# A change to a kernel

A Trainium2 kernel in raw Bass. Each change is traced through the code before it is run; then its result is given, and at the end why.

## The inputs

From the reference program:

~~~python
D_MODEL = 1024
BATCH = 1
SEQ = 1024
DEPTH = 1
DEC_BATCH = 8
DEC_SEQ = 16
PAST_LEN = 256
CHUNK = 64
HEAD_DIM = 64
D_MIX = D_MODEL
D_FOX = D_MIX // 4
H_FOX = D_FOX // HEAD_DIM
D_BAND = D_MIX // 4
H_BAND = D_BAND // HEAD_DIM
D_LRU = D_MIX // 2
LRU_BLOCKS = 8
LRU_BW = D_LRU // LRU_BLOCKS
LRU_CONV = 4
RGLRU_C = 8.0
BAND_PREV = 8
BAND_LEN = (BAND_PREV + 1) * CHUNK
BAND_KEEP = BAND_PREV * CHUNK
REL_CLIP = 128
N_REL = REL_CLIP + CHUNK
D_FF = 3 * D_MODEL
FFN_CONV = 3
FOX_QBLOCK = 128
RMS_EPS = 1e-6
NEG_INF = -1e30
ATTN_SCALE = HEAD_DIM ** -0.5
SPLIT_SIZES = (D_FOX, D_FOX, D_FOX, H_FOX, D_LRU, D_LRU, D_BAND, D_BAND, D_BAND)
N_IN = 3 * D_FOX + H_FOX + 2 * D_LRU + 3 * D_BAND
kernel_name = 'hybrid_streaming_encoder_step'
~~~

The reference program's inputs, by name, type and shape:

~~~text
x_prompt: float32 [1, 1024, 1024]
x_sample: float32 [8, 16, 1024]
cache_fox_k: float32 [1, 8, 256, 4, 64]
cache_fox_v: float32 [1, 8, 256, 4, 64]
cache_fox_logf: float32 [1, 8, 256, 4]
cache_band_k: float32 [1, 8, 256, 4, 64]
cache_band_v: float32 [1, 8, 256, 4, 64]
state_lru_h: float32 [1, 8, 512]
state_lru_conv: float32 [1, 8, 3, 512]
state_ffn_conv: float32 [1, 8, 2, 3072]
norm_g: float32 [1, 4, 1024]
w_in: float32 [1, 1024, 2564]
b_forget: float32 [1, 4]
lru_conv_w: float32 [1, 4, 512]
lru_conv_b: float32 [1, 512]
lru_wa: float32 [1, 8, 64, 64]
lru_ba: float32 [1, 512]
lru_wx: float32 [1, 8, 64, 64]
lru_bx: float32 [1, 512]
lru_lambda: float32 [1, 512]
rel_bias: float32 [1, 4, 192]
w_out: float32 [1, 1024, 1024]
w_up: float32 [1, 1024, 6144]
ffn_conv_w: float32 [1, 3, 3072]
ffn_conv_b: float32 [1, 3072]
w_down: float32 [1, 3072, 1024]
~~~

## The kernel

This version passes the check below. Parts that the changes do not touch are left out, as marked.

~~~python
# ... lines 1 to 3 stand in the diff
F32 = mybir.dt.float32
F32R = mybir.dt.float32r
BF16 = mybir.dt.bfloat16
ALU = mybir.AluOpType
ACT = mybir.ActivationFunctionType
AX = mybir.AxisListType
P = 128
D = 1024
KD = D // P
SEQ = 1024
NPT = SEQ // P
NS, TS = 8, 16
T = SEQ + NS * TS
NT = T // P
CW = T // 3
PAST = 256
CHUNK, HD = 64, 64
H = 4
DH = H * HD
DL = 512
LT = DL // P
# ... lines 25 to 36 left out
LH = LCONV - 1
LPAD = LH + SEQ + NS * (LH + TS)
LW = LPAD - LH
FH = FCONV - 1
FPAD = FH + SEQ + NS * (FH + TS)
FW = FPAD - FH
C_FQ, C_FK, C_FV, C_FA = 0, DH, 2 * DH, 3 * DH
C_X = 3 * DH + H
C_Y = C_X + DL
C_BQ = C_Y + DL
C_BK, C_BV = C_BQ + DH, C_BQ + 2 * DH
UNITS = [("x", C_X), ("x", C_X + 256), ("y", C_Y), ("y", C_Y + 256), ("fk", C_FK), ("fv", C_FV),
# ... lines 49 to 72 stand in the diff
    def prompt(kind, order):
        return [unit((kind, 2 * hp, q), (kind, 2 * hp + 1, q)) for q in order for hp in range(H // 2)]
    def pairs_of(kind):
        return [unit((kind, 2 * u), (kind, 2 * u + 1)) for u in range(2)]
    def with_turns(turns, units):
        mixed = [x for p, turn in enumerate(turns) for x in (turn, units[p])]
# ... lines 79 to 85 left out
STEPS = attention_steps()
NSTEP = len(STEPS)
NUNIT = NSTEP // 2
REAL = [n for n, st in enumerate(STEPS) if st[0][0] != "k"]
COUNT = {n: r for r, n in enumerate(REAL)}
NREAL = len(REAL)
NOUT = NREAL // 2
KEY_TURNS = [n for n, st in enumerate(STEPS) if st[0] == "kt"]
# ... lines 94 to 101 left out
def key_blocks(step):
    if step[0] == "pf":
        return 0, step[2] + 1
    first = max(0, step[2] - 4)
# ... lines 106 to 113 stand in the diff
                lot = [(kind + "_p", t0, np_, 0)]
            else:
                lot = [(kind + "_scr", t0, 3, 0)]
                if tg == 1:
                    lot.append((kind + "_p", 4, 2, 1))
                if tg == 2:
                    lot.append((kind + "_p", 6, 2, 0))
            if tg == 2:
                lot.append((kind + "_s", 8, 1, 2))
            lots.append(lot)
    return lots
STORES = stage_stores()
def stores_until(slot, s):
    return sum(len(STORES[q]) for q in range(s + 1) if q % 2 == slot)
def bank_of(q):
    return (6 + q) % 8
class Chain:
    def __init__(self, eng, sem):
        self.eng, self.sem, self.base, self.n = eng, sem, 0, 0
    def __call__(self, ins):
        self.n += 1
        ins.then_inc(self.sem, 1)
        self.eng.wait_ge(self.sem, self.base + self.n)
def encoder_step(nc, i, o):
    with ExitStack() as ctx:
        def sb(name, shape, dt=F32, stack=ctx):
            return stack.enter_context(nc.sbuf_tensor(name, shape, dt))
        def sem(name):
            return ctx.enter_context(nc.semaphore(name))
# ... lines 143 to 147 left out
        lru_state = sb("lru_state", [P, LT, 36])
        stat = sb("stat", [P, 320])
        logf = sb("logf", [P, NT, H])
        with ExitStack() as s:
            act_hi = sb("act_hi", [P, KD, T], F32R, s)
            act_lo = sb("act_lo", [P, KD, T], F32R, s)
        with ExitStack() as s:
            kt_f = sb("kt_f", [P, 2, T], F32, s)
            kt_b = sb("kt_b", [P, 2, T], F32, s)
            v_f = sb("v_f", [P, NT, DH], F32, s)
            v_b = sb("v_b", [P, NT, DH], F32, s)
            cache_v = sb("cache_v", [P, NS, 2, DH], F32, s)
# ... lines 160 to 163 left out
        with ExitStack() as s:
            x1_back = sb("x1_back", [P, NT, D], F32, s)
            ffn_rows = sb("ffn_rows", [18, DFF], F32, s)
# ... lines 167 to 172 stand in the diff
            cache_k_low = sb("cache_k_low", [P, NS // 2, 2, DH], F32, s)
# ... lines 174 to 181 stand in the diff
            square0 = sb("square0", [P, D], F32, s)
            chan_rows = sb("chan_rows", [P, 6, P], F32, s)
        with ExitStack() as s:
            f_acc = sb("f_acc", [P, NT, D], F32, s)
            f_hi = sb("f_hi", [P, FG, T], F32R, s)
            f_lo = sb("f_lo", [P, FG, T], F32R, s)
# ... lines 188 to 190 left out
        mix = sb("mix", [P, KD, T])
        with ExitStack() as s:
            gate_w = sb("gate_w", [P, 2, LT, P], F32, s)
            xpad = sb("xpad", [P, LPAD], F32, s)
            xconv = sb("xconv", [P, LW], F32, s)
# ... lines 196 to 204 stand in the diff
            k_rows = sb("k_rows", [P, NT, DH], F32, s)
            fox_mask_s = sb("fox_mask_s", [P, SK], F32, s)
            band_bias_s = sb("band_bias_s", [P, SK], F32, s)
            upper = sb("upper", [P, SK], F32, s)
            cache_logf = sb("cache_logf", [P, 2 * NS, H], F32, s)
        with ExitStack() as s:
            wx_hi = sb("wx_hi", [P, 2048], F32R, s)
            wx_lo = sb("wx_lo", [P, 2048], F32R, s)
# ... lines 213 to 219 stand in the diff
        state_rows = probs_t[:, 1, 512:1024]
        PS = ctx.enter_context(nc.psum_tensor("PS", [P, 8, 512], F32))
        x1_dram = nc.dram_tensor("x1_scratch", [T, D], F32, kind="Internal").ap()
        cum_dram = nc.dram_tensor("cum_scratch", [H, SEQ], F32, kind="Internal").ap()
        rel_dram = nc.dram_tensor("rel_scratch", [P, H * 384], F32, kind="Internal")
        kv_dram = {k + "_scr": nc.dram_tensor(k + "_scratch", [T, DH], F32, kind="Internal").ap() for k in ("bk", "bv")}
        kv_out = {}
        for kind, name in (("fk", "fox_k"), ("fv", "fox_v"), ("bk", "band_k"), ("bv", "band_v")):
# ... lines 228 to 233 left out
        w_in = i["w_in"][0]
# ... lines 235 to 241 left out
        def lru_const(k, j):
            return chan[:, 0, k * LT + j:k * LT + j + 1]
        lam = chan[:, 0, 7 * LT:8 * LT]
        h0 = chan[:, 0, 32:64].rearrange("p (b j) -> p b j", j=LT)
        lru_hist = chan[:, 2, 0:96].rearrange("p (b k j) -> p b k j", k=LH, j=LT)
# ... lines 247 to 269 left out
        rms_ready = sem("rms_ready")
        hi_ready = sem("hi_ready")
        lo_ready = sem("lo_ready")
# ... lines 273 to 280 stand in the diff
        conv_ready = sem("conv_ready")
        decay_ready = sem("decay_ready")
        root_ready = sem("root_ready")
        lru_done = sem("lru_done")
        lam_exp = sem("lam_exp")
# ... lines 286 to 295 stand in the diff
        logf_ready = sem("logf_ready")
        logf_turned = sem("logf_turned")
        cum_ready = sem("cum_ready")
# ... lines 299 to 351 left out
        R_OUT = 2 * NU
# ... lines 353 to 358 left out
        def ring(r, tiles, spare):
            assert COUNT[FIRST["pb"]] % 4 == 0
            s = r % 4
            if r < COUNT[FIRST["pb"]]:
                return (tiles[:, 0, :], tiles[:, 1, :], raw[:, spare, :], gains[:, spare, :])[s]
# ... lines 364 to 368 left out
        def probs_t_of(r):
            return ring(r, probs_t, 1)
        def turned_x(t):
            b0 = 6 - 2 * (t % 2)
            return PS[:, b0:b0 + 2, :].rearrange("p b (k c) -> p (b k) c", c=P)
        block = ctx.enter_context(nc.Block())
        @block.sync
        def _(sp):
            for t in range(3):
                sp.dma_start(x_in[:, t, :], rows_of(xp, xs, t)).then_inc(x_loaded[t], 16)
                if t == 0:
                    sp.dma_start(gains[:, 0, :], i["norm_g"][0, 0:1, :].to_broadcast([P, D]))\
                      .then_inc(gain_loaded, 16)
            def load_half(r, dst, src):
                if r >= 2:
                    sp.wait_ge(w_lo_ready, r - 1)
                sp.dma_start(dst, src).then_inc(raw_loaded[r % 2], 16)
# ... lines 386 to 393 stand in the diff
                sp.wait_ge(y_ready, t - 2)
# ... lines 395 to 403 stand in the diff
                if q == 0:
                    sp.wait_ge(probs_turned, COUNT[LAST["sf"]] + 1)
                    sp.wait_ge(att_out, outputs_until(LAST["sf"]))
                load_half(r, raw[:, r % 2, :].rearrange("p (k c) -> p k c", k=2),
                          w_out[k0 * P:(k0 + 2) * P, h * 512:(h + 1) * 512].rearrange("(k p) c -> p k c", p=P))
            sp.wait_ge(probs_turned, NREAL)
            sp.wait_ge(att_out, NOUT)
            for g in range(2):
                sp.dma_start(gains[:, g, :], i["norm_g"][0, 1 + g:2 + g, :].to_broadcast([P, D]))\
                  .then_inc(gain2_loaded, 16)
            def load_group_half(g, r0, k):
                sp.wait_ge(w_lo_ready, r0 + k - 1)
                if k < 2 * FG:
                    sp.dma_start(raw[:, k % 2, :].rearrange("p (k c) -> p k c", k=KD),
                                 w_up[:, bass.ds(g * (FG * P) + (k % 2 * DFF + k // 2 * P), P)]
                                 .rearrange("(k p) c -> p k c", p=P)).then_inc(raw_loaded[k % 2], 16)
                else:
                    sp.dma_start(raw[:, k % 2, :], w_down[bass.ds(g * (FG * P) + (k - 2 * FG) * P, P), :])\
# ... lines 422 to 424 left out
            for t in range(NT):
                if t == 0:
                    sp.wait_ge(att_out_used, NOUT)
                else:
                    sp.wait_ge(x1_ready, t)
                sp.dma_start(x_res[:, :], rows_of(xp, xs, t)).then_inc(res_loaded, 16)
            for k in range(2, 6):
                load_group_half(0, R_FFN, k)
            with sp.Fori(1, NG) as g:
                for k in range(6):
                    load_group_half(g, g * 6 + R_FFN, k)
            sp.wait_ge(y2_ready, NT)
            sp.dma_start(gains[:, 0, :], i["norm_g"][0, 3:4, :].to_broadcast([P, D])).then_inc(gain3_loaded, 16)
            sp.wait_ge(x1_stored, 16 * NT)
            sp.wait_ge(val_done, FT)
            sp.dma_start(x1_back[:, :, :], x1_dram.rearrange("(c p) d -> p c d", p=P)).then_inc(x1_loaded, 16)
            for t in range(NT):
                sp.wait_ge(y_final, t + 1)
                sp.dma_start(rows_of(yp, ys, t), f_acc[:, t, :]).then_inc(y_stored, 16)
            sp.wait_ge(y_stored, 16 * NT)
        @block.gpsimd
        def _(pool):
# ... lines 447 to 476 left out
            for s, lot in enumerate(STORES):
                pool.wait_ge(out_used, KV_OUTS[s] + 1)
                for name, t0, n, c in lot:
                    dst = kv_dram.get(name)
                    if dst is None:
                        dst = kv_out[name]
                    row0 = t0 - (4 if name in ("bk_p", "bv_p") else 0)
                    row0 = 0 if name.endswith("_s") else row0
                    pool.dma_start(tile_rows(dst, row0, n), stage[:, s % 2, c:c + n, :])\
                        .then_inc(stage_stored[s % 2], 16)
            last = len(STORES) - 1
            for q in range(2):
                pool.wait_ge(stage_stored[q], 16 * stores_until(q, last))
            pool.wait_ge(lru_done, LT)
# ... lines 491 to 509 left out
            pool.dma_start(o["fox_logf_s"].rearrange("l b s h -> (l b s) h"), logf[:, NPT, :]).then_inc(stored, 16)
# ... lines 511 to 513 left out
            pool.wait_ge(out_done, last_output(NU - 2) + 1)
            pool.dma_start(cum_b[:, :, :], cum_dram.rearrange("(a h) c -> a h c", a=1).to_broadcast([P, H, SEQ]))\
                .then_inc(cum_loaded, 16)
            pool.wait_ge(out_done, NO)
# ... lines 518 to 542 left out
            def load_cache_k(name):
                src = i[name][0].rearrange("b (k p) h d -> p b k (h d)", p=P)
                for half, dst in enumerate((cache_k_low, cache_k_high)):
                    pool.dma_start(dst[:, :, :, :], src[:, 4 * half:4 * half + 4]).then_inc(cache_k_loaded, 16)
            def load_cache_v(name):
                src = i[name][0].rearrange("b (k p) h d -> p b k (h d)", p=P)
                for half in range(2):
                    pool.dma_start(cache_v[:, 4 * half:4 * half + 4, :, :], src[:, 4 * half:4 * half + 4])\
# ... lines 551 to 566 left out
            for t in range(NT):
                pool.wait_ge(f_normed, t + 1)
                pool.tensor_tensor(f_acc[:, t, :], f_acc[:, t, :], x1_back[:, t, :], ALU.add).then_inc(y_final, 1)
# ... lines 570 to 574 left out
        def _(act):
            step = Chain(act, act_step)
            def norm_hi(t):
                act.wait_ge(x_turned, t + 1)
# ... lines 579 to 587 stand in the diff
                act.wait_ge(x_loaded[t % 3], 16 * (t // 3 + 1))
                step(act.activation(square0[:, :], x_in[:, t % 3, :], ACT.Square,
                                    accum_out=stat[:, SS0 + t:SS0 + t + 1]))
                act.activation(stat[:, RM0 + t:RM0 + t + 1], stat[:, SS0 + t:SS0 + t + 1], ACT.Sqrt,
# ... lines 592 to 594 left out
                if t in FIRST_SPLITS:
                    split_unit_half(0, FIRST_SPLITS.index(t))
            norm_hi(NT - 1)
            def split_unit(u):
                if u >= 3:
                    act.wait_ge(out_done, last_output(u - 3) + 1)
                for half in range(2):
# ... lines 602 to 610 stand in the diff
                    act.wait_ge(out_done, n + 1)
                    act.activation(mix[:, MIX_OF_X[j], :].rearrange("p (b c) -> p b c", b=3), banks[:, :, 0:CW],
                                   ACT.Copy).then_inc(out_used, 1)
                    if j == 0:
                        act.wait_ge(chan_turned, 1)
                        act.activation(chan[:, 0:4, :].rearrange("p s c -> p (s c)"), PS[:, 6, :], ACT.Copy)\
                           .then_inc(chan_ready, 1)
                        act.activation(chan[:, 4:6, :].rearrange("p s c -> p (s c)"), PS[:, 7, 0:256], ACT.Copy)\
                           .then_inc(chan_ready, 1)
                        act.wait_ge(lam_exp, 1)
                        act.activation(stat[:, TMP + LT:TMP + 2 * LT], stat[:, TMP:TMP + LT], ACT.Exp, scale=-1.0)\
                           .then_inc(lam_exp_ready, 1)
                elif kind == "y":
                    act.wait_ge(out_done, n + 1)
                    act.activation(mix[:, 2 + j, :].rearrange("p (b c) -> p b c", b=3), banks[:, :, 0:CW],
                                   ACT.Gelu_apprx_tanh).then_inc(out_used, 1)
                elif kind in ("gate_r", "gate_i"):
                    if kind == "gate_r" and j >= 1:
                        act.wait_ge(lru_done, j)
                    act.wait_ge(out_done, n + 1)
                    if kind == "gate_r" and j == 0:
                        act.wait_ge(chan_ready, 2)
                    g = 0 if kind == "gate_r" else 1
                    act.activation((gate_r, gate_i)[g][:, :].rearrange("p (b c) -> p b c", b=3),
                                   banks[:, :, 0:LW // 3], ACT.Sigmoid, bias=lru_const(5 + g, j)).then_inc(out_used, 1)
                    if g:
                        act.wait_ge(out_used, n + 1)
                        if j == 0:
                            act.wait_ge(lam_ready, 2)
                        step(act.activation(xpad[:, 0:LW], gate_r[:, :], ACT.Tanh, scale=stat[:, SP4 + j:SP4 + j + 1]))
                        act.activation(gate_r[:, :], gate_r[:, :], ACT.Exp, scale=stat[:, SP8 + j:SP8 + j + 1])\
# ... lines 642 to 652 stand in the diff
                    act.activation(mix[:, (0 if kind == "fq" else 6) + j, :].rearrange("p (b c) -> p b c", b=3),
                                   banks[:, :, 0:CW], ACT.Copy, scale=QS).then_inc(out_used, 1)
                    if kind == "fq" and j == 0:
                        act.wait_ge(state_turned, 1)
                        act.activation(state_rows[0:36, :], PS[0:36, 7, :], ACT.Copy).then_inc(rows_ready, 1)
# ... lines 658 to 670 stand in the diff
            def turned_back(r):
                n = REAL[r]
                act.wait_ge(probs_turned, r + 1)
                if r >= 4:
# ... lines 675 to 677 left out
                if r == 2:
                    act.wait_ge(w_lo_ready, 2 * NU)
                w = 3 * P if STEPS[n][0][0] == "s" else widths(n)
                act.activation(probs_t_of(r)[:, 0:w], PS[:, 4:6, :].rearrange("p b c -> p (b c)")[:, 0:w], ACT.Copy)\
# ... lines 682 to 688 left out
            def out_split(q):
                if q == 0:
                    act.wait_ge(att_out, outputs_until(LAST["sb"]))
                split_hi(R_OUT + q, w_hi[:, q // 2, (q % 2) * 1024:(q % 2 + 1) * 1024])
            assert not is_real(0) and not is_real(1)
            for m in range(NUNIT):
# ... lines 695 to 702 left out
                if m in OUT_SPLITS:
                    out_split(OUT_SPLITS.index(m))
            act.wait_ge(att_out_used, NOUT)
            def mix_hi(t):
                act.activation(act_hi[:, :, t * P:(t + 1) * P], mix[:, :, t * P:(t + 1) * P], ACT.Copy)\
                   .then_inc(hi_ready, 1)
            mix_hi(0)
            for q in (6, 7):
                split_hi(R_OUT + q, wx_hi[:, (q - 6) * 1024:(q - 5) * 1024])
            for t in range(1, MIX_AHEAD):
                mix_hi(t)
            def split_group_half(q, k):
                act.wait_ge(raw_loaded[k % 2], q)
                act.activation(w_hi[:, k // 2, (k % 2) * 1024:(k % 2 + 1) * 1024], raw[:, k % 2, :], ACT.Copy)\
                   .then_inc(w_hi_ready, 1)
            def landed(g, k):
                return (g * 3 + (R_FFN // 2 + k // 2 + 1)) * 16
            def h2_half(t):
                act.wait_ge(y2_turned, t + 1)
                act.activation(act_hi[:, :, t * P:(t + 1) * P],
                               PS[:, 4:6, :].rearrange("p b (k c) -> p (b k) c", c=P), ACT.Copy).then_inc(h2_hi, 1)
# ... lines 724 to 749 left out
            def ffn_tile(j, c):
# ... lines 751 to 753 left out
                act.activation(gate_pad[:, FH:FH + 2 * CW].rearrange("p (b c) -> p b c", b=2), PS[:, 0:2, 0:CW],
                               ACT.Copy)
                act.activation(gate_pad[:, FH + 2 * CW:FH + SEQ], PS[:, 2, 0:SEQ - 2 * CW], ACT.Copy)
                act.activation(gate_pad[:, FH + SEQ:].rearrange("p (b c) -> p b c", b=NS)[:, :, FH:],
                               PS[:, 2, SEQ - 2 * CW:CW].rearrange("p (b c) -> p b c", b=NS), ACT.Copy)\
# ... lines 759 to 761 left out
            def ffn_hi(j, c):
                act.wait_ge(f_ready, j + 1)
                act.activation(f_hi[:, c, :], gate_pad[:, FH:FH + T], ACT.Copy).then_inc(f_hi_ready, 1)
            def ffn_group(g, more):
                for c in range(FG):
                    ffn_tile(g * FG + c, c)
                    ffn_hi(g * FG + c, c)
                    if more:
                        act.wait_ge(val_done, g * FG + (c + 1))
                        for half in range(2):
                            split_group_half(landed(g + 1, 2 * c + half), 2 * c + half)
# ... lines 773 to 779 left out
            def state_rows_out(c):
                act.wait_ge(ffn_turned, c + 1)
                act.activation(ffn_rows[:, c * 512:(c + 1) * 512], PS[0:18, bank_of(8 + c), :], ACT.Copy)\
# ... lines 783 to 793 left out
        def _(dve):
            step = Chain(dve, dve_step)
            def subtract(out, a, hi):
                return dve.tensor_tensor(out, a, hi.bitcast(F32), ALU.subtract)
            def softplus_of_minus(out, z, e, n, tmp):
                q, q2, s = (stat[:, tmp + k * n:tmp + (k + 1) * n] for k in range(3))
                step(dve.tensor_scalar(q, e, 2.0, None, ALU.add))
# ... lines 801 to 804 left out
                for k in (15, 13, 11, 9, 7, 5, 3):
                    step(dve.scalar_tensor_tensor(s, s, 1.0 / k, q2, ALU.add, ALU.mult))
                step(dve.scalar_tensor_tensor(s, s, 1.0, q, ALU.add, ALU.mult))
                step(dve.tensor_scalar(q, z, -1.0, 0.0, ALU.mult, ALU.max))
                return dve.scalar_tensor_tensor(out, s, 2.0, q, ALU.mult, ALU.add)
            def norm_lo(t):
                dve.wait_ge(hi_ready, t + 1)
                cols = slice(t * P, (t + 1) * P)
# ... lines 813 to 822 stand in the diff
                dve.wait_ge(rms_ready, t + 1)
                step(dve.reciprocal(stat[:, RR0 + t:RR0 + t + 1], stat[:, RM0 + t:RM0 + t + 1]))
                if t >= 2:
# ... lines 826 to 830 left out
                if t in FIRST_SPLITS:
                    split_unit_half(0, FIRST_SPLITS.index(t))
            norm_lo(NT - 1)
            def split_unit(u):
                for half in range(2):
                    split_unit_half(u, half)
            pitch = LH + TS
            def lru_conv(j):
                x = mix[:, MIX_OF_X[j], :]
                dve.wait_ge(out_used, OUTS.index(("x", j // 2, j)) + 1)
# ... lines 841 to 843 left out
                news = x[:, SEQ:T].rearrange("p (b c) -> p b c", b=NS)
# ... lines 845 to 848 left out
                step(dve.tensor_scalar(xconv[:, :], xpad[:, 0:LW], lru_const(0, j), lru_const(4, j), ALU.mult, ALU.add))
                for k in range(1, LCONV):
                    ins = dve.scalar_tensor_tensor(xconv[:, :], xpad[:, k:k + LW], lru_const(k, j), xconv[:, :],
                                                   ALU.mult, ALU.add)
                    if k < LCONV - 1:
                        step(ins)
                ins.then_inc(conv_ready, 1)
            def lru_scan(j):
                dve.wait_ge(decay_ready, j + 1)
                step(dve.tensor_tensor(gate_i[:, :], gate_i[:, :], xconv[:, :], ALU.mult))
                step(dve.scalar_tensor_tensor(gate_i[:, :], gate_r[:, :], 1.0, gate_i[:, :], ALU.add, ALU.mult))
                dve.wait_ge(root_ready, j + 1)
                step(dve.tensor_tensor(gate_i[:, :], gate_i[:, :], xpad[:, 0:LW], ALU.mult))
                starts = slice(SEQ + LH - 1, SEQ + LH - 1 + pitch * (NS - 1) + 1, pitch)
                dve.memset(gate_r[:, starts], 0.0)
                step(dve.tensor_copy(gate_i[:, starts], h0[:, :, j]))
                step(dve.tensor_tensor_scan(xconv[:, :], gate_r[:, :], gate_i[:, :], 0.0, ALU.mult, ALU.add))
                first = SEQ + LH
                y = mix[:, 2 + j, :]
                dve.wait_ge(out_used, OUTS.index(("y", 2 + j // 2, j)) + 1)
                dve.tensor_tensor(y[:, 0:SEQ], y[:, 0:SEQ], xconv[:, 0:SEQ], ALU.mult)
                ys_ = y[:, SEQ:T].rearrange("p (b c) -> p b c", b=NS)
                last = first + (NS - 1) * pitch
                dve.tensor_tensor(ys_[:, 0:NS - 1, :], ys_[:, 0:NS - 1, :],
                                  xconv[:, first:last].rearrange("p (b c) -> p b c", c=pitch)[:, :, 0:TS], ALU.mult)
                dve.tensor_tensor(ys_[:, NS - 1, :], ys_[:, NS - 1, :], xconv[:, last:last + TS], ALU.mult)
                dve.tensor_copy(lru_state[:, j, 0:1], xconv[:, SEQ - 1:SEQ])
# ... lines 876 to 883 stand in the diff
            step(softplus_of_minus(stat[:, SP4:SP4 + LT], lam, stat[:, TMP + LT:TMP + 2 * LT], LT, TMP + 2 * LT))
            dve.tensor_scalar(stat[:, SP8:SP8 + LT], stat[:, SP4:SP4 + LT], -8.0, None, ALU.mult).then_inc(lam_ready, 1)
            dve.wait_ge(lam_ready, 1)
            dve.tensor_scalar(stat[:, SP4:SP4 + LT], stat[:, SP4:SP4 + LT], 4.0, None, ALU.mult).then_inc(lam_ready, 1)
            lru_conv(0)
            split_unit(3)
            split_unit(4)
            for j in range(LT):
                lru_scan(j)
                if j < LT - 1:
                    split_unit(5 + j)
                    lru_conv(j + 1)
            for u in range(8, NU):
# ... lines 897 to 906 stand in the diff
            dve.tensor_scalar(logf[:, :, :].rearrange("p t h -> p (t h)"), az, -1.0, None, ALU.mult)\
               .then_inc(logf_ready, 1)
            step(dve.memset(one_rows, 1.0))
            dve.wait_ge(logf_turned, 1)
            dve.tensor_tensor_scan(cum_rows, one_rows, PS[0:H, 6:8, :].rearrange("p b c -> p (b c)"), 0.0,
                                   ALU.mult, ALU.add).then_inc(cum_ready, 1)
            def spread_queries(tile0):
                dve.wait_ge(q_blocks_zero, 1)
                for h in range(H):
                    t, rows = h // 2, slice(64 * (h % 2), 64 * (h % 2) + 64)
                    last = dve.tensor_copy(q_blocks[rows, :, t, TS * h:TS * (h + 1)],
                                           mix[rows, tile0 + t, SEQ:T].rearrange("p (b c) -> p b c", b=NS))
                last.then_inc(q_blocks_ready, 1)
            def new_frames_mask():
# ... lines 921 to 926 left out
                step(dve.tensor_reduce(fox_mask_s[:, PAST:SK], future.rearrange("p g c -> p c g"), AX.X, ALU.add))
            def forget_rows():
                blk = stat[:, BLK:BLK + NS]
                new = logf[:, NPT, :].rearrange("p (h a) -> p h a", a=1).to_broadcast([P, H, TS])
# ... lines 931 to 952 left out
            def take_scores(n):
# ... lines 954 to 960 left out
                if st[0][0] == "k":
                    kt = kt_f if st[0] == "kf" else kt_b
                    cols, w = (slice(0, SEQ), SEQ) if st[1] < 2 else (slice(SEQ, T), P)
                    dve.tensor_copy(kt[:, st[1] % 2, cols], src[:, 0:w]).then_inc(scores_used, 1)
# ... lines 965 to 983 left out
            def normalise(r):
# ... lines 985 to 990 left out
                if st[0][0] == "s":
                    for b2 in range(2):
                        rows, c0 = slice(64 * b2, 64 * b2 + 64), 512 + TS * (2 * st[1] + b2)
# ... lines 994 to 999 left out
            def take_output(v):
                st, bank = STEPS[REAL[2 * v]], 6 + v % 2
                dve.wait_ge(att_out, v + 1)
                if st[0][0] == "s":
                    tile0 = 0 if st[0] == "sf" else 6
                    c0 = SEQ + 2 * TS * st[1]
# ... lines 1006 to 1018 left out
            for m in range(NUNIT):
# ... lines 1020 to 1037 left out
                if m in OUT_SPLITS:
                    q = OUT_SPLITS.index(m)
                    cols = slice((q % 2) * 1024, (q % 2 + 1) * 1024)
                    split_lo(R_OUT + q, w_hi[:, q // 2, cols], w_lo[:, q // 2, cols])
            take_output(NOUT - 1)
            def mix_lo(t):
                cols = slice(t * P, (t + 1) * P)
                dve.wait_ge(hi_ready, NT + t + 1)
                subtract(act_lo[:, :, cols], mix[:, :, cols], act_hi[:, :, cols]).then_inc(lo_ready, 1)
            mix_lo(0)
            for q in (6, 7):
                half = slice((q - 6) * 1024, (q - 5) * 1024)
# ... lines 1050 to 1053 left out
            def split_group_half(r, k):
                cols = slice((k % 2) * 1024, (k % 2 + 1) * 1024)
                dve.wait_ge(w_hi_ready, r + 1)
                subtract(w_lo[:, k // 2, cols], raw[:, k % 2, :], w_hi[:, k // 2, cols]).then_inc(w_lo_ready, 1)
            def h2_lo_half(t):
                cols = slice(t * P, (t + 1) * P)
# ... lines 1060 to 1062 left out
            for t in range(NT):
# ... lines 1064 to 1075 left out
                dve.tensor_tensor(x1[:, :], x1[:, :], x_res[:, :], ALU.add).then_inc(x1_ready, 1)
# ... lines 1077 to 1091 left out
            def ffn_tile(j, c):
# ... lines 1093 to 1103 left out
                dve.scalar_tensor_tensor(gate_conv[:, :], gate_pad[:, 2:2 + FW], ffn_const[:, bass.ds(j + 2 * FT, 1)],
                                         gate_conv[:, :], ALU.mult, ALU.add).then_inc(fconv_ready, 1)
# ... lines 1106 to 1111 left out
                first = SEQ + FH
# ... lines 1113 to 1116 left out
                dve.tensor_tensor(gate_pad[:, FH + T - TS:FH + T], PS[:, 5, CW - TS:CW],
                                  gate_conv[:, FW - TS:FW], ALU.mult).then_inc(f_ready, 1)
                dve.wait_ge(f_hi_ready, j + 1)
                subtract(f_lo[:, c, :], gate_pad[:, FH:FH + T], f_hi[:, c, :]).then_inc(f_lo_ready, 1)
            def add_output(g, q):
                dve.wait_ge(down_done, g * 18 + (q + 1))
                acc = f_acc[:, q // 2, (q % 2) * 512:(q % 2 + 1) * 512]
                dve.tensor_tensor(acc, acc, PS[:, bank_of(q), :], ALU.add).then_inc(added, 1)
            def ffn_tiles(g, more):
                for c in range(FG):
                    ffn_tile(g * FG + c, c)
                    if more:
                        for half in range(2):
                            split_group_half(g * 6 + (R_FFN + 6 + 2 * c + half), 2 * c + half)
# ... lines 1131 to 1156 left out
        def _(pe):
            bank_cols = lambda b, w: PS[:, b, 0:w]
            def turn(out, in_, rows=P):
                return pe.transpose(out, in_, ident[0:rows, 0:rows])
            acts = (act_hi, act_lo)
            def channels_out(banks, w, width=P, chunks=range(3)):
                for n, (wp, ap) in enumerate(((0, 0), (0, 1), (1, 0))):
                    for k in range(KD):
                        for c in chunks:
                            last = pe.matmul(PS[0:width, banks + c, 0:CW], w(wp, k),
                                             acts[ap][:, k, c * CW:(c + 1) * CW],
                                             start=(n == 0 and k == 0), stop=(n == 2 and k == KD - 1))
                return last
            pe.wait_ge(consts_ready, 2)
            def turn_x(t):
                pe.wait_ge(y_ready, t + 1)
                if t >= 2:
                    pe.wait_ge(lo_ready, t - 1)
                for k in range(KD):
                    last = turn(turned_x(t)[:, k, :], y_in[:, t % 2, k * P:(k + 1) * P])
                last.then_inc(x_turned, 1)
            def first_output(j, c, last):
                pe.wait_ge(w_lo_ready, 2)
                pe.wait_ge(lo_ready, 3 * (c + 1))
                w0 = [w[:, 0, :].rearrange("p (k c) -> p k c", k=KD) for w in (w_hi, w_lo)]
                ins = channels_out(3 * j, lambda part, k: w0[part][:, k, j * P:(j + 1) * P], chunks=[c])
                if last:
                    ins.then_inc(out_done, 1)
            for t in range(4):
                turn_x(t)
            first_output(0, 0, False)
# ... lines 1188 to 1198 left out
            pe.wait_ge(chan_loaded, 16 * 12)
            for s in range(6):
                last = turn(PS[:, 6 + s // 4, (s % 4) * P:(s % 4 + 1) * P], chan_rows[:, s, :])
            last.then_inc(chan_turned, 1)
            first_output(1, 2, True)
            seen = {0}
            w_units = [w[:, 0, :].rearrange("p (k c) -> p k c", k=KD) for w in (w_hi, w_lo)]
            for n, (kind, u, j) in enumerate(OUTS):
                if n < 2:
                    continue
                b0 = 3 * (n % 2)
                if n >= 2:
                    pe.wait_ge(out_used, n - 1)
# ... lines 1212 to 1218 stand in the diff
                    for m, (ap, wp) in enumerate(((0, 0), (0, 1), (1, 0))):
# ... lines 1220 to 1243 stand in the diff
                if (kind, j) == ("fq", 1):
                    pe.wait_ge(rows_ready, 1)
                    pe.wait_ge(logf_ready, 1)
                    for t in range(NPT):
                        last = turn(PS[0:H, 6 + t // 4, (t % 4) * P:(t % 4 + 1) * P], logf[:, t, :])
                    last.then_inc(logf_turned, 1)
            def turn_keys(n):
# ... lines 1251 to 1259 left out
                if st[0] == "kt":
                    cached = cache_k_low if st[1] < 2 else cache_k_high
                    for b2 in range(2):
                        for t in range(2):
                            for k in range(2):
                                c0 = (2 * t + k) * P
                                last = turn(PS[:, 2 * s + b2, c0:c0 + P],
                                            cached[:, 2 * (st[1] % 2) + b2, k, t * P:(t + 1) * P])
                else:
                    t = st[1] % 2
                    for b, c in enumerate(range(NPT) if st[1] < 2 else [NPT]):
                        last = turn(PS[:, 2 * s + b // 4, (b % 4) * P:(b % 4 + 1) * P],
                                    k_rows[:, c, t * P:(t + 1) * P])
                last.then_inc(scores_ready, 1)
            def prompt_scores(m):
# ... lines 1275 to 1277 left out
                k0, nk = key_blocks(STEPS[2 * m])
# ... lines 1279 to 1285 left out
                for b, n_b in chunks:
                    masked = fox and b == len(chunks) - 1
                    c0 = (k0 + 4 * b) * P
                    for s in range(2):
                        rows = slice(64 * s, 64 * s + 64)
                        last = pe.matmul(PS[:, 2 * s + b, 0:n_b * P], mix[rows, tile, q * P:(q + 1) * P],
                                         kt[rows, t, c0:c0 + n_b * P], start=not masked, stop=True,
# ... lines 1293 to 1295 left out
            def sample_scores(n):
# ... lines 1297 to 1318 left out
                for t in range(2):
                    for b2 in range(2):
                        b = 2 * p + b2
                        c0 = SEQ + TS * b
# ... lines 1323 to 1355 left out
            def values(v):
# ... lines 1357 to 1370 left out
                if st[0][0] == "p":
                    vals = v_f if st[0] == "pf" else v_b
                    k0, nk = key_blocks(st)
# ... lines 1374 to 1379 left out
                else:
                    new = v_f if st[0] == "sf" else v_b
                    for s in range(2):
                        turned = probs_t_of(2 * v + s)
                        for t in range(2):
                            for b2 in range(2):
                                b = 2 * (st[1] + s) + b2
                                c0 = 256 * s + (2 * t + b2) * 64
# ... lines 1388 to 1393 left out
            pe.wait_ge(out_used, NO)
# ... lines 1395 to 1419 left out
            pe.wait_ge(w_lo_ready, R_OUT + 4)
            for t in range(NT):
# ... lines 1422 to 1424 left out
                for h in range(2):
                    if t == 0 and h == 1:
                        pe.wait_ge(w_lo_ready, R_OUT + 8)
# ... lines 1428 to 1441 left out
            pe.wait_ge(w_lo_ready, R_FFN + 1)
# ... lines 1443 to 1445 left out
            pe.wait_ge(w_lo_ready, R_FFN + 2)
# ... lines 1447 to 1450 left out
            def down(g, q, ks):
                t, cols = q // 2, slice((q % 2) * 512, (q % 2 + 1) * 512)
# ... lines 1453 to 1464 left out
            def ffn_group(g, tiles, is_last):
                for c in tiles:
                    j = g * FG + c
                    for half in range(2):
                        pe.wait_ge(w_lo_ready, g * 6 + (R_FFN + 2 * c + half + 1))
                        if c == 0:
                            pe.wait_ge(added, g * 18 + (13, 16)[half])
                        else:
                            pe.wait_ge((gate_evac, f_ready)[half], j)
                        up_product(c, half, range(3)).then_inc((gate_done, val_done)[half], 1)
                pe.wait_ge(w_lo_ready, g * 6 + (R_FFN + 6))
# ... lines 1476 to 1513 left out
def kernel(**inputs):
# ... lines 1515 to 1518 left out
    arrays, ins, outs = {}, {}, {}
    for name in _NAMES:
        a = np.ascontiguousarray(inputs[name])
        arrays[f"in_{name}"] = a
        ins[name] = nc.dram_tensor(f"in_{name}", a.shape, mybir.dt.from_np(a.dtype), kind="ExternalInput").ap()
    for name, shape in _OUTPUTS:
        outs[name] = nc.dram_tensor(f"out_{name}", shape, F32, kind="ExternalOutput").ap()
# ... lines 1526 to 1528 left out
~~~

## The check

Each version is built for the chip and then run in the instruction-level simulator with its race detector on. The run must end, and the outputs must be finite and agree with the reference within bounds. A version can fail by a data race, a semaphore race, a deadlock, NaN or inf, wrong values, a read of memory that it has not written, or a refusal by the build. The simulator fills memory that was never written with NaN and refuses most reads of bytes that still belong to an earlier tile. The race detector takes semaphore waits and drains, with what follows from them, as order. Queue order serves between TensorE's matmuls and transposes, except in the row-tile case below; on another engine it does not order a compute instruction's write after an earlier compute instruction's read, whatever the distance. It also counts as data races, when nothing orders them, two engines on one PSUM bank and 32-partition quadrant, reads included; two matmuls from different row tiles of one tiling mode into one bank and quadrant; and two Pool instructions in which different Q7 cores both read or both write the same 16 partitions, the cores being counted from each operand's start partition. A wait on an engine's compute instruction covers its earlier compute instructions. Most reads of SBUF or PSUM bytes last written under another tensor's name are refused, padding included.

## Change 1, to the kernel above

~~~diff
--- before.py
+++ after.py
@@ -1,3 +1,4 @@
+import itertools
 from contextlib import ExitStack
 import concourse.bass as bass
 from concourse import mybir
@@ -49,24 +50,31 @@
          ("bk", C_BK), ("bv", C_BV), ("fq", C_FQ), ("bq", C_BQ)]
 KV = ("fk", "fv", "bk", "bv")
 NU = len(UNITS)
+FV = 5
+FVW = DH + H
+def unit_half(w, u, half):
+    n = KD // 2 * (FVW if u == FV else DH)
+    return w[:, 2048 * (u % 3) + half * n:2048 * (u % 3) + (half + 1) * n]
+def unit_of(w, u):
+    width = FVW if u == FV else DH
+    return w[:, 2048 * (u % 3):2048 * (u % 3) + KD * width].rearrange("p (k c) -> p k c", k=KD)
 MIX_OF_X = [0, 1, 6, 7]
 def projection_outputs():
     outs = []
     for u, (kind, _) in enumerate(UNITS):
         first = {"x": 2 * u, "y": 2 * (u - 2)}.get(kind, 0)
-        outs += [(kind, u, first + c) for c in range(3 if kind in KV else 2)]
+        if kind != "bk":
+            outs += [(kind, u, first + c) for c in range(3 if kind in KV else 2)]
     for j, after in enumerate(GATES_AFTER):
         at = outs.index(after) + 1
         outs[at:at] = [("gate_r", None, j), ("gate_i", None, j)]
-    at = outs.index(("bv", 7, 2)) + 1
-    outs[at:at] = [("fa", None, 0)]
     return outs
 GATES_AFTER = [("y", 2, 0), ("y", 3, 3), ("fk", 4, 2), ("fv", 5, 2)]
 OUTS = projection_outputs()
 NO = len(OUTS)
-KV_OUTS = [n for n, out in enumerate(OUTS) if out[0] in KV]
+KV_OUTS = [n for n, out in enumerate(OUTS) if out[0] in KV for _ in range(2 if out[0] == "bv" else 1)]
 def last_output(u):
-    return max(n for n, o in enumerate(OUTS) if o[1] == u)
+    return max(n for n, o in enumerate(OUTS) if o[1] == (7 if u == 6 else u))
 def attention_steps():
     def unit(a, b):
         return [a, b]
@@ -106,8 +114,8 @@
     return first, step[2] - first + 1
 def stage_stores():
     lots = []
-    for kind in KV:
-        for tg in range(3):
+    for kinds in (("fk",), ("fv",), ("bk", "bv")):
+        for tg, kind in itertools.product(range(3), kinds):
             t0 = 3 * tg
             np_ = 3 if tg < 2 else 2
             if kind[0] == "f":
@@ -167,6 +175,10 @@
             square3 = sb("square3", [P, D], F32, s)
         sb("region_a", [P, 2 * KD * T])
         with ExitStack() as s:
+            w_hi_all = sb("w_hi_all", [P, 3 * 2048 + 32], F32R, s)
+            sb("w_gap", [P, 96], F32, s)
+            w_lo_all = sb("w_lo_all", [P, 3 * 2048 + 32], F32R, s)
+        with ExitStack() as s:
             w_hi = sb("w_hi", [P, 3, 2048], F32R, s)
             w_lo = sb("w_lo", [P, 3, 2048], F32R, s)
         with ExitStack() as s:
@@ -174,8 +186,11 @@
             cum_b = sb("cum_b", [P, H, SEQ], F32, s)
             kt_s = sb("kt_s", [P, NS, 2, PAST], F32, s)
             cache_k_high = sb("cache_k_high", [P, NS // 2, 2, DH], F32, s)
-        sb("region_w", [P, 2 * 3 * 2048])
-        raw = sb("raw", [P, 2, 1024])
+        sb("region_w", [P, 2 * 3 * 2048 + 224])
+        raw_all = sb("raw", [P, 2 * 1040])
+        raw = raw_all[:, 16:16 + 2048].rearrange("p (s c) -> p s c", s=2)
+        def raw_half(r):
+            return raw_all[:, 1040 * (r % 2):1040 * (r % 2 + 1)] if r // 2 == FV else raw[:, r % 2, :]
         with ExitStack() as s:
             x_in = sb("x_in", [P, 3, D], F32, s)
             y_in = sb("y_in", [P, 2, D], F32, s)
@@ -196,9 +211,6 @@
             gate_r = sb("gate_r", [P, LW], F32, s)
             gate_i = sb("gate_i", [P, LW], F32, s)
             stage = sb("stage", [P, 2, 3, DH], F32, s)
-            fa_raw = sb("fa_raw", [P, KD, H], F32, s)
-            fa_hi = sb("fa_hi", [P, KD, H], F32R, s)
-            fa_lo = sb("fa_lo", [P, KD, H], F32R, s)
         with ExitStack() as s:
             probs = sb("probs", [P, 2, 1024], F32, s)
             probs_t = sb("probs_t", [P, 2, 1024], F32, s)
@@ -213,7 +225,6 @@
             x_res = sb("x_res", [P, D], F32, s)
             x1 = sb("x1", [P, D], F32, s)
             y2 = sb("y2", [P, D], F32, s)
-        fa_rows = probs_t[0:H, :, :].rearrange("p a b -> p (a b)")[:, 0:T]
         cum_rows = probs[0:H, 0, 0:SEQ]
         one_rows = probs[0:H, 1, 0:SEQ]
         rel_rows = k_rows[:, 0:6, :].rearrange("p a b -> p (a b)").rearrange("p (h c) -> p h c", h=H)
@@ -273,8 +284,6 @@
         raw_loaded = [sem("raw_loaded0"), sem("raw_loaded1")]
         w_hi_ready = sem("w_hi_ready")
         w_lo_ready = sem("w_lo_ready")
-        fa_loaded = sem("fa_loaded")
-        fa_split = sem("fa_split")
         gate_w_loaded = sem("gate_w_loaded")
         out_done = sem("out_done")
         out_used = sem("out_used")
@@ -286,10 +295,8 @@
         lam_ready = sem("lam_ready")
         stage_stored = [sem("stage_stored0"), sem("stage_stored1")]
         att_tables = sem("att_tables")
-        fa_turned = sem("fa_turned")
         fa_arg_ready = sem("fa_arg_ready")
         fa_exp_ready = sem("fa_exp_ready")
-        fa_ready = sem("fa_ready")
         eps_ready = sem("eps_ready")
         lam_exp_ready = sem("lam_exp_ready")
         y_stored = sem("y_stored")
@@ -386,8 +393,9 @@
             def load_in(r):
                 c0 = UNITS[r // 2][1]
                 k0 = 4 * (r % 2)
-                load_half(r, raw[:, r % 2, :].rearrange("p (k c) -> p k c", k=4),
-                          w_in[k0 * P:(k0 + 4) * P, c0:c0 + 256].rearrange("(k p) c -> p k c", p=P))
+                width = FVW if r // 2 == FV else DH
+                load_half(r, raw_half(r).rearrange("p (k c) -> p k c", k=4),
+                          w_in[k0 * P:(k0 + 4) * P, c0:c0 + width].rearrange("(k p) c -> p k c", p=P))
             load_in(0)
             load_in(1)
             for t in range(3, NT):
@@ -395,9 +403,6 @@
                 sp.dma_start(x_in[:, t % 3, :], rows_of(xp, xs, t)).then_inc(x_loaded[t % 3], 16)
             for r in range(2, 2 * NU):
                 load_in(r)
-                if r == 4:
-                    sp.dma_start(fa_raw[:, :, :], w_in[:, C_FA:C_FA + H].rearrange("(k p) c -> p k c", p=P))\
-                      .then_inc(fa_loaded, 16)
             for q in range(8):
                 r = R_OUT + q
                 h, k0 = q // 4, 2 * (q % 4)
@@ -579,9 +584,9 @@
                 act.activation(act_hi[:, :, t * P:(t + 1) * P], turned_x(t), ACT.Copy).then_inc(hi_ready, 1)
             def split_hi(r, dst):
                 act.wait_ge(raw_loaded[r % 2], 16 * (r // 2 + 1))
-                act.activation(dst, raw[:, r % 2, :], ACT.Copy).then_inc(w_hi_ready, 1)
+                act.activation(dst, raw_half(r), ACT.Copy).then_inc(w_hi_ready, 1)
             def split_unit_half(u, half):
-                split_hi(2 * u + half, w_hi[:, u % 3, half * 1024:(half + 1) * 1024])
+                split_hi(2 * u + half, unit_half(w_hi_all, u, half))
             act.wait_ge(eps_ready, 1)
             act.activation(stat[:, TMP:TMP + 1], stat[:, EPSC:EPSC + 1], ACT.Sqrt)
             for t in range(NT):
@@ -602,9 +607,7 @@
                     split_unit_half(u, half)
             for u in range(1, 3):
                 split_unit(u)
-            act.wait_ge(fa_loaded, 16)
-            act.activation(fa_hi[:, :, :], fa_raw[:, :, :], ACT.Copy).then_inc(fa_split, 1)
-            staged = 0
+            staged, pending = 0, []
             for n, (kind, u, j) in enumerate(OUTS):
                 banks = PS[:, 3 * (n % 2):3 * (n % 2) + 3, :]
                 if kind == "x":
@@ -642,11 +645,15 @@
                            .then_inc(decay_ready, 1)
                         act.activation(xpad[:, 0:LW], xpad[:, 0:LW], ACT.Sqrt).then_inc(root_ready, 1)
                 elif kind in KV:
-                    if staged >= 2:
-                        act.wait_ge(stage_stored[staged % 2], 16 * stores_until(staged % 2, staged - 2))
                     act.wait_ge(out_done, n + 1)
-                    act.activation(stage[:, staged % 2, :, :], banks[:, :, 0:DH], ACT.Copy).then_inc(out_used, 1)
-                    staged += 1
+                    for part in range(2 if kind == "bv" else 1):
+                        if staged >= 2:
+                            act.wait_ge(stage_stored[staged % 2], 16 * stores_until(staged % 2, staged - 2))
+                        ins = act.activation(stage[:, staged % 2, :, :], banks[:, :, DH * part:DH * (part + 1)], ACT.Copy)
+                        staged += 1
+                    if kind == "fv":
+                        ins = act.activation(logf[:, 3 * j:3 * j + 3, :], banks[:, :, DH:FVW], ACT.Copy)
+                    ins.then_inc(out_used, 1)
                 elif kind in ("fq", "bq"):
                     act.wait_ge(conv_ready, LT)
                     act.wait_ge(out_done, n + 1)
@@ -658,13 +665,13 @@
                         act.wait_ge(fa_arg_ready, 1)
                         act.activation(stat[:, TMP + 72:TMP + 108], stat[:, TMP + 36:TMP + 72], ACT.Exp, scale=-1.0)\
                            .then_inc(fa_exp_ready, 1)
-                elif kind == "fa":
-                    act.wait_ge(lru_done, LT)
-                    act.wait_ge(out_done, n + 1)
-                    act.activation(fa_rows.rearrange("p (b c) -> p b c", b=3), banks[0:H, :, 0:CW], ACT.Copy)\
-                       .then_inc(out_used, 1)
-                if u is not None and n == last_output(u) and u + 3 < NU:
-                    split_unit(u + 3)
+                for v in ((6, 7) if u == 7 else (u,)):
+                    if v is not None and n == last_output(v) and v + 3 < NU:
+                        pending.append(v + 3)
+                if n + 1 == NO or OUTS[n + 1][0] not in ("gate_r", "gate_i"):
+                    for v in pending:
+                        split_unit(v)
+                    pending = []
             def widths(n):
                 st = STEPS[n]
                 return SK if st[0][0] == "s" else P * key_blocks(st)[1]
@@ -813,10 +820,9 @@
                 subtract(act_lo[:, :, cols], turned_x(t), act_hi[:, :, cols]).then_inc(lo_ready, 1)
             def split_lo(r, hi, lo):
                 dve.wait_ge(w_hi_ready, r + 1)
-                subtract(lo, raw[:, r % 2, :], hi).then_inc(w_lo_ready, 1)
+                subtract(lo, raw_half(r), hi).then_inc(w_lo_ready, 1)
             def split_unit_half(u, half):
-                cols = slice(half * 1024, (half + 1) * 1024)
-                split_lo(2 * u + half, w_hi[:, u % 3, cols], w_lo[:, u % 3, cols])
+                split_lo(2 * u + half, unit_half(w_hi_all, u, half), unit_half(w_lo_all, u, half))
             dve.memset(stat[:, EPSC:EPSC + 1], EPS).then_inc(eps_ready, 1)
             dve.wait_ge(gain_loaded, 16)
             for t in range(NT):
@@ -876,8 +882,6 @@
                 dve.tensor_copy(lru_state[:, j, 1:9], xconv[:, first + TS - 1:last + TS:pitch]).then_inc(lru_done, 1)
             for u in range(1, 3):
                 split_unit(u)
-            dve.wait_ge(fa_split, 1)
-            subtract(fa_lo[:, :, :], fa_raw[:, :, :], fa_hi[:, :, :]).then_inc(fa_ready, 1)
             dve.wait_ge(chan_ready, 2)
             dve.scalar_tensor_tensor(stat[:, TMP:TMP + LT], lam, -1.0, lam, ALU.mult, ALU.max).then_inc(lam_exp, 1)
             dve.wait_ge(lam_exp_ready, 1)
@@ -897,10 +901,10 @@
                 split_unit(u)
             z, az, e = (stat[:, TMP + 36 * k:TMP + 36 * (k + 1)] for k in range(3))
             dve.wait_ge(bf_loaded, 16)
-            dve.wait_ge(fa_turned, 1)
+            dve.wait_ge(out_used, OUTS.index(("fv", FV, 2)) + 1)
             bf = stat[:, BF_:BF_ + H].rearrange("p (a h) -> p a h", a=1).to_broadcast([P, NT, H])
             step(dve.tensor_tensor(z.rearrange("p (t h) -> p t h", h=H),
-                                   PS[:, 6, 0:NT * H].rearrange("p (t h) -> p t h", h=H), bf, ALU.add))
+                                   logf[:, :, :], bf, ALU.add))
             dve.scalar_tensor_tensor(az, z, -1.0, z, ALU.mult, ALU.max).then_inc(fa_arg_ready, 1)
             dve.wait_ge(fa_exp_ready, 1)
             step(softplus_of_minus(az, z, e, 36, TMP + 36 * 3))
@@ -1212,7 +1216,9 @@
                 if u is not None and u not in seen:
                     seen.add(u)
                     pe.wait_ge(w_lo_ready, 2 * u + 2)
-                    w_units = [w[:, u % 3, :].rearrange("p (k c) -> p k c", k=KD) for w in (w_hi, w_lo)]
+                    w_units = [unit_of(w, u) for w in (w_hi_all, w_lo_all)]
+                    if kind == "bv":
+                        w_units = [w[:, 0:4096].rearrange("p (s k c) -> p k s c", s=2, k=KD) for w in (w_hi_all, w_lo_all)]
                 if kind in ("x", "y", "fq", "bq"):
                     last = channels_out(b0, lambda part, k: w_units[part][:, k, (j % 2) * P:(j % 2 + 1) * P])
                 elif kind in KV:
@@ -1220,24 +1226,19 @@
                         for k in range(KD):
                             for c in range(3):
                                 t = 3 * j + c
-                                last = pe.matmul(bank_cols(b0 + c, DH), acts[ap][:, k, t * P:(t + 1) * P],
-                                                 w_units[wp][:, k, :], start=(m == 0 and k == 0),
-                                                 stop=(m == 2 and k == KD - 1))
+                                width = {"fk": DH, "fv": FVW, "bv": 2 * DH}[kind]
+                                moving = w_units[wp][:, k, :, :] if kind == "bv" else w_units[wp][:, k, :]
+                                last = pe.matmul(bank_cols(b0 + c, width), acts[ap][:, k, t * P:(t + 1) * P],
+                                                 moving, start=(m == 0 and k == 0), stop=(m == 2 and k == KD - 1))
                 elif kind in ("gate_r", "gate_i"):
                     pe.wait_ge(conv_ready, j + 1)
                     pe.wait_ge(gate_w_loaded, 64)
                     for c in range(3):
                         last = pe.matmul(bank_cols(b0 + c, LW // 3), gate_w[:, int(kind == "gate_i"), j, :],
                                          xconv[:, c * (LW // 3):(c + 1) * (LW // 3)], start=True, stop=True)
-                else:
-                    pe.wait_ge(fa_ready, 1)
-                    last = channels_out(b0, lambda part, k: (fa_hi, fa_lo)[part][:, k, :], H)
                 last.then_inc(out_done, 1)
                 if (kind, j) == ("fq", 0):
-                    pe.wait_ge(out_used, OUTS.index(("fa", None, 0)) + 1)
-                    for t in range(NT):
-                        last = turn(PS[:, 6, t * H:(t + 1) * H], fa_rows[:, t * P:(t + 1) * P], H)
-                    last.then_inc(fa_turned, 1)
+                    pe.wait_ge(lru_done, LT)
                     for k in range(LT):
                         last = turn(PS[0:36, 7, k * P:(k + 1) * P], lru_state[:, k, :])
                     last.then_inc(state_turned, 1)
~~~

### Trace

1. The hunks in order.
- Import of `itertools`.
- `FV`, `FVW`, `unit_half`, `unit_of`: unit 5 becomes 260 columns wide. The "bk" and "fa" outputs leave OUTS, and `KV_OUTS` and `last_output` change.
- `stage_stores`: bk and bv lots interleave.
- New tensors `w_hi_all`, `w_gap`, `w_lo_all` overlay `w_hi`, `w_lo`. `region_w` grows, and `raw` becomes a view of `raw_all` with `raw_half`.
- `fa_raw`, `fa_hi`, `fa_lo`, `fa_rows` and the semaphores fa_loaded, fa_split, fa_turned, fa_ready go.
- SP: `load_in` takes 260 columns for unit 5, and the fa load goes.
- ACT: splits write `w_hi_all`; KV evacuation handles two parts for bv and writes logf for fv; `pending` delays splits past gates.
- DVE: splits write `w_lo_all`, and `z` comes from logf instead of PSUM bank 6.
- PE: `w_units` comes from the `_all` tensors, bv uses a 512-wide moving operand, and the fa product and its turns go.

2. Unit geometry. Unit 5 starts at C_FV = 512 and C_FA = 768, so 260 columns are fv plus fa. `unit_half` gives n = 4 * 260 = 1040; slot 2 starts at 4096, so the halves are 4096:5136 and 5136:6176, and 6176 = 3 * 2048 + 32, the tensor's width. Other units keep 1024 per half. `raw` is columns 16:2064, halves 16:1040 and 1040:2064; `raw_half(10)` is 0:1040 and `raw_half(11)` is 1040:2080. The two halves never overlap, and all are one tensor's name.

3. Output order. OUTS now runs x 0,1 (u 0), x 2,3 (u 1), y 0, gates 0, y 1, y 2, y 3, gates 1, fk x3, gates 2, fv x3, gates 3, bv x3, fq, bq. KV_OUTS has 3 + 3 + 6 = 12 entries and STORES has 3 + 3 + 6 = 12 lots, bk before bv in each tg. ACT's part 0 is `banks[:, :, 0:256]`, from w slot 6 % 3 = 0 (bk), and part 1 is from slot 7 % 3 = 1 (bv). The view `w[:, 0:4096]` as `(s k c)` agrees with that. `pe.wait_ge(w_lo_ready, 2 * u + 2)` is 16 for u = 7, covering units 6 and 7.

4. Can the delayed splits deadlock? Unit 5 follows `("y", 2, 1)`, whose next output is y, so it splits at once. Unit 6 is due at `("y", 3, 3)` and is held until gate_i 1; DVE takes unit 6 after `lru_scan(1)`, which needs gate_i 1 first. Unit 7 is held past gates 2, and DVE takes it after `lru_scan(2)`. Unit 8 is held past gates 3, and DVE takes it after all scans. Unit 9 comes at the last bv, where `last_output(6)` equals `last_output(7)`. In each case ACT's held split comes before what PE needs it for. No cycle appears in the printed lines.

5. Stage reuse for bv. Part 1 waits `stage_stored[staged % 2]` for the lot staged two earlier. Pool issues lots s by `out_used >= KV_OUTS[s] + 1`; the lots awaited belong to earlier outputs, whose `out_used` has been raised. For the third bv, staged 10 and 11 wait for lots 8 and 9, both from the second. That closes. `out_used` rides the last ACT instruction, so the wait covers the earlier ones.

6. Removed waits. `pe.wait_ge(lru_done, LT)` now stands before turning `lru_state`, replacing the order that came through "fa" on ACT. DVE waits `out_used` for `("fv", FV, 2)`, and logf columns 0:9 are written in three j parts by then. The later in-place logf write follows steps of the same chain.

7. Space in the weight overlay. `w_hi_all` is 6176 * 4 = 24704 bytes, `w_gap` 384, `w_lo_all` 24704, total 49792. `region_w` is (12288 + 224) * 4 = 50048 bytes, so it covers them. Relative to the region, `w_hi` is 0:24576 and `w_lo` is 24576:49152, while `w_lo_all` starts at 24704 + 384 = 25088. So `w_lo` and `w_lo_all` do not start at one place: they are 512 bytes apart, if the allocator packs tensors end to end; whatever padding it adds, the names differ.

8. Who still reads `w_hi` and `w_lo`? After the attention, `out_split` writes `w_hi[:, q // 2, ...]` and DVE `w_lo` under the same names, then the FFN does the same. Those close. In the projection, the writers are now only `unit_half(w_hi_all, u, half)` and `unit_half(w_lo_all, u, half)`. In PE, the diff replaces the `w_units` line inside the OUTS loop. Does every projection reader follow?

9. `first_output` is printed in the kernel and no hunk touches it:
`w0 = [w[:, 0, :].rearrange("p (k c) -> p k c", k=KD) for w in (w_hi, w_lo)]`.
It waits `w_lo_ready >= 2` and `lo_ready >= 3 * (c + 1)`. The first call is `first_output(0, 0, False)` after `turn_x(3)`. By then ACT has written `w_hi_all[:, 0:2048]` and DVE `w_lo_all[:, 0:2048]`, as `split_unit_half(0, ...)` now directs. The first matmul (wp = 0, k = 0) reads `w_hi[:, 0, 0:128]`, bytes 0:512 of the region, last written under `w_hi_all`. No instruction has written `w_hi` yet: its first writer is `out_split(0)`, far later. The check refuses such a read.

10. The second pass (wp = 1, k = 0, j = 0) reads `w_lo[:, 0, 0:128]`, bytes 24576:25088. Those are `w_hi_all`'s tail, 24576:24704, which unit 5 fills only later, and `w_gap`, which nothing ever writes. Even without the name rule these bytes are unwritten and hold NaN. Past them, every `w_lo` column would be displaced by 128 floats. So the fault is met on every schedule.

11. The line `w_units = [w[:, 0, :]... for w in (w_hi, w_lo)]` before the loop also survives, but OUTS[2] is `("x", 1, 2)`, u = 1 not in `seen`, so it is replaced before use. Harmless.

12. Build legality. The bv moving operand is [P, 2, 256] into a [P, 512] bank: 512 fp32, one bank, which the Trainium skill's PSUM page allows as the limit for one matmul. fv's 260 columns fit too. Whether the builder objects to a 3-D moving operand against a 2-D output is not stated by the Trainium skill. It remains a small risk.

13. Weighing. The certain fault is `first_output` reading `w_hi` and `w_lo` after the split moved to `w_hi_all` and `w_lo_all`; it is met at the first projection matmul, before anything in steps 3 to 6. Semaphores order the accesses, so it should not show as a race. A refusal by the build over the bv operand's shape would come earlier, but nothing printed supports it. The forecast is a refused read of unwritten bytes or of another tensor's bytes.

Verdict before the run: it reads memory that it has not written, or goes out of bounds (chance of passing: 3 in 100).

### Result

The version read memory that it had not written, or went out of bounds.

~~~text
RuntimeError: Attempt to read data for sbuf tensor w_hi (id: 32) accessed memory that's potentially conflicting with
  - w_hi_all (line 148, 
~~~

## Trying a fix

Steps 9 and 10 found this fault. The message refuses a read of `w_hi` (id 32) whose bytes belong to `w_hi_all`, then is cut: that is `first_output`, which still builds `w0` from `w_hi` and `w_lo`. It must take both unit 0 parts from the `_all` tensors, as must the surviving initial `w_units`.

~~~diff
--- before.py
+++ after.py
@@ -1183,5 +1183,5 @@
                 pe.wait_ge(w_lo_ready, 2)
                 pe.wait_ge(lo_ready, 3 * (c + 1))
-                w0 = [w[:, 0, :].rearrange("p (k c) -> p k c", k=KD) for w in (w_hi, w_lo)]
+                w0 = [unit_of(w, 0) for w in (w_hi_all, w_lo_all)]
                 ins = channels_out(3 * j, lambda part, k: w0[part][:, k, j * P:(j + 1) * P], chunks=[c])
                 if last:
@@ -1207,5 +1207,5 @@
             first_output(1, 2, True)
             seen = {0}
-            w_units = [w[:, 0, :].rearrange("p (k c) -> p k c", k=KD) for w in (w_hi, w_lo)]
+            w_units = [unit_of(w, 0) for w in (w_hi_all, w_lo_all)]
             for n, (kind, u, j) in enumerate(OUTS):
                 if n < 2:
~~~

`unit_of(w, 0)` gives columns 0:2048 as eight blocks of 256, the layout `unit_half` fills, and `w_lo_ready >= 2` covers both halves. No space or semaphore count changes. What remains is what the early stop hid: the 12 interleaved stage lots, the delayed splits, and left-out lines that may rely on order once supplied by "fa" or on the old output count. The printed counts close, so passing is likely. Chance of passing: 80 in 100.

The patched version passed the check.

The run confirms that with both lists built from the `_all` tensors the whole change passes; the patched version was not run on a chip. It cures the fault, adds no wait and gives up no part of the change. The try's "as must the surviving initial `w_units`" is false: that list is replaced at `OUTS[2]` before any matmul uses it, so by the code only the `w0` line is needed for the cure; the `w_units` line was not tested alone. The forecast's "the 12 interleaved stage lots" is false: there are 12 lots, but only the six of bk and bv interleave. Its doubt about left-out lines was a guess.

## Why change 1 failed

The check refuses most reads of SBUF or PSUM bytes last written under another tensor's name, this matmul's included, however well the read is ordered. Before the change the splits wrote unit 0 under the same names that `first_output` reads, so this line was safe.

For the high part the bytes coincide. With the tensors packed, the old low-part product would read its weights 128 floats early, so by the code's arithmetic a chip would compute the first x outputs wrong (not run).

The trace in hindsight. The forecast was right, and step 9 decided it. Step 10 is false in "The second pass (wp = 1": the tuples are `((0, 0), (0, 1), (1, 0))`, so wp is 1 only in the third pass; its bytes 24576:25088 recount correctly. Step 12 left open whether the builder takes the three-dimensional moving operand; the failing run got past the build, and the patched version keeps that operand. Step 7's packing is a guess about the allocator, but the name refusal does not need it. Step 8's "After the attention" is loose: `out_split` is called inside the attention loop, `for m in range(NUNIT)`, under `if m in OUT_SPLITS`; the verdict does not rest on it. Step 11 holds.

To carry over. When a change moves a buffer's writers to a new overlay tensor, search for every reader of the old name, including the special-case path for the first unit outside the main loop, and compare the start bytes of both layouts.
